# A change to a kernel

A Trainium2 kernel in Tile. Each change is traced through the code before it is run; then its result is given, and at the end why.

## The inputs

From the reference program:

~~~python
D_MODEL = 1024
BATCH = 1
SEQ = 1024
DEPTH = 1
DEC_BATCH = 1
DEC_SEQ = 64
PAST_LEN = 256
CHUNK = 64
N_SB_HEADS = 8
SB_HEAD_DIM = D_MODEL // N_SB_HEADS
D_SB = N_SB_HEADS * SB_HEAD_DIM
SB_BLOCK = 128
N_SG_GROUPS = 4
D_SG = D_MODEL
SG_GROUP_DIM = D_SG // N_SG_GROUPS
SG_CHUNK = 128
N_MEM = 256
N_MEM_HEADS = 4
MEM_HEAD_DIM = D_MODEL // N_MEM_HEADS
D_MEMQ = N_MEM_HEADS * MEM_HEAD_DIM
N_BRANCH = 3
D_FF = -(-8 * D_MODEL // (3 * 256)) * 256
IN_SIZES = (D_SB, D_SB, D_SB, D_SG, D_SG, D_MEMQ)
D_IN = sum(IN_SIZES) + N_BRANCH * D_MODEL
EPS = 1e-6
kernel_name = "stickbreak_gmlp_memory_stream_encoder"
_first_inputs = setup_inputs
_narrow_inputs = setup_inputs
~~~

The reference program's inputs, by name, type and shape:

~~~text
x_prompt: float32 [1, 1024, 1024]
x_sample: float32 [1, 64, 1024]
cache_sb_k: float32 [1, 1, 256, 8, 128]
cache_sb_v: float32 [1, 1, 256, 8, 128]
cache_mem_k: float32 [1, 1, 256, 4, 256]
cache_mem_v: float32 [1, 1, 256, 4, 256]
mem_prompt: float32 [1, 256, 1024]
g_pre_mix: float32 [1, 1024]
w_in: float32 [1, 1024, 9216]
b_gate: float32 [1, 3072]
ln_sg_g: float32 [1, 1024]
ln_sg_b: float32 [1, 1024]
w_spatial: float32 [1, 4, 128, 128]
b_spatial: float32 [1, 4, 128]
g_mem: float32 [1, 1024]
w_mem_kv: float32 [1, 1024, 2048]
w_branch: float32 [1, 3, 1024, 1024]
w_out: float32 [1, 1024, 1024]
g_post_mix: float32 [1, 1024]
g_pre_ffn: float32 [1, 1024]
w_ffn_in: float32 [1, 1024, 5632]
w_ffn_out: float32 [1, 2816, 1024]
g_post_ffn: float32 [1, 1024]
~~~

## The kernel

This version passes the check below. Parts that the changes do not touch are left out, as marked.

~~~python
import math
from contextlib import ExitStack
import concourse.bass as bass
import concourse.tile as tile
from concourse import mybir
from concourse.masks import make_identity
from concourse._compat import with_exitstack
F32 = mybir.dt.float32
F32R = mybir.dt.float32r
AF = mybir.ActivationFunctionType
ALU = mybir.AluOpType
AX = mybir.AxisListType
P = 128
T = 1088
HT = 544
D = 1024
D_FF = 2816
EPS = 1e-6
NSLOT = 40
NSMALL = 11
# ... lines 21 to 33 stand in the diff
OT = 24
SB_GAP = 3
CR_EARLY = 1
CR_NEXT = 3
LA_OUT = 3
LA_MEM = 2
LA_WIN = 2
LA_F1 = 2
# ... lines 42 to 47 stand in the diff
BACKLOG_MEM = 6
BACKLOG_OUT = 10
BACKLOG_END = 6
X_AHEAD = 4
AHEAD = 4
COST = {"pe": (0.0, 0.0), "act": (0.1, 0.00084), "dve": (0.07, 0.00105), "pool": (0.2, 0.0022)}
class Engine:
    def __init__(self, clocks, name, engine):
        self.clocks, self.name, self.engine = clocks, name, engine
    def __getattr__(self, op):
        fn = getattr(self.engine, op)
        def call(*a, **k):
            r = fn(*a, **k)
            rest = list(a) + [v for n, v in k.items() if n not in ("out", "accum_out")]
            outs = [k[n] for n in ("out", "accum_out") if n in k]
            if "out" not in k:
                outs.append(rest.pop(0))
            self.clocks.account(self.name, op, outs, [x for x in rest if hasattr(x, "tensor")])
            return r
        return call
class Clocks:
# ... lines 69 to 72 left out
    def account(self, e, op, outs, ins):
        start = self.t[e]
        for x in ins:
            w = self.wrote.get(x.tensor.name)
            if w:
                start = max(start, w[0] + (0 if w[1] == e else self.LATENCY))
        for x in outs:
            for d in (self.wrote, self.read):
                w = d.get(x.tensor.name)
                if w and w[1] != e:
                    start = max(start, w[0] + self.LATENCY)
        n = max(math.prod(list(x.shape)[1:]) for x in outs + ins) if e != "pe" else math.prod(list(outs[0].shape)[1:])
        if e == "sync":
            self.t[e] = start + 0.45
            nbytes = math.prod(list(outs[0].shape)) * 4
            self.t["bus"] = max(self.t["bus"], start + 1) + nbytes / 360e3
            end = self.t["bus"] + 1
        elif e == "pe":
# ... lines 91 to 107 left out
    def at(self, *tiles):
        return max([self.wrote.get(x.tensor.name, (0,))[0] for x in tiles], default=0) + self.LATENCY
    def done(self, x):
# ... lines 111 to 128 left out
):
    clocks = Clocks()
    clock, at = clocks.t, clocks.at
    nc = Engines(tc.nc, clocks)
    ctx.enter_context(tc.manual_schedule())
    keep = ctx.enter_context(tc.tile_pool(name="keep", bufs=1))
    sm = ctx.enter_context(tc.tile_pool(name="sm", bufs=4))
# ... lines 136 to 139 left out
    def nm(s):
        cnt[0] += 1
        return f"{s}_{cnt[0]}"
    def A(shape, dt=F32, s="a"):
        return arena.tile(shape, dt, tag="s", name=nm(s), bufs=NSLOT)
    def U(shape, dt=F32, s="u"):
        return arena.tile(shape, dt, tag="u", name=nm(s), bufs=NSMALL)
    banks = {"b": [], "t": []}
    def PB():
        t = ps.tile([P, 1024], F32, tag="b", name=nm("pb"), bufs=3)
        banks["b"] = banks["b"][-2:] + [t]
        return t
    def PT():
        t = ps.tile([P, 512], F32, tag="t", name=nm("pt"), bufs=2)
        banks["t"] = banks["t"][-1:] + [t]
        return t
    def psum_free(tag, n=1):
        h = banks[tag]
        return clocks.done(h[n - 1]) if len(h) == (3 if tag == "b" else 2) else 0
    def dtile(shape, s):
        return dram.tile(shape, F32, tag=s, name=s)
# ... lines 161 to 164 left out
    def load(dst, src):
        nc.sync.dma_start(dst, src)
    def store(dst, src):
        nc.sync.dma_start(dst, src)
    def act(out, in_, f=AF.Copy, **kw):
        nc.scalar.activation(out, in_, f, **kw)
    def sub(out, a, b):
        nc.vector.tensor_tensor(out, a, b, op=ALU.subtract)
    def add(out, a, b):
        nc.vector.tensor_tensor(out, a, b, op=ALU.add)
    def mul(out, a, b):
        nc.vector.tensor_tensor(out, a, b, op=ALU.mult)
    def lighter(src, n, cost_dve):
        t = at(src)
        return max(clock["dve"], t) + cost_dve < max(clock["act"], t) + 0.1 + 0.00084 * n
    def split(src, hi, lo):
        n = math.prod(list(src.shape)[1:])
        if src.space == bass.MemoryType.SB and lighter(src, n, DVE_BIAS + 0.07 + 0.00057 * n):
            nc.vector.tensor_copy(hi, src)
        else:
            act(hi, src)
        sub(lo, src, f32(hi))
    def mm3(out, wh, wl, xh, xl, start, stop):
        nc.tensor.matmul(out, lhsT=wh, rhs=xh, start=start, stop=False)
        nc.tensor.matmul(out, lhsT=wh, rhs=xl, start=False, stop=False)
        nc.tensor.matmul(out, lhsT=wl, rhs=xh, start=False, stop=stop)
    def tp(out, in_):
        n = in_.shape[0]
        nc.tensor.transpose(out, in_, ident[:n, :n])
    ident = keep.tile([P, P], F32, tag="ident", name="ident")
    make_identity(tc.nc, ident)
# ... lines 196 to 200 left out
    c_gpm, c_gpf = cols[:, 64:72], cols[:, 72:80]
    ones1 = keep.tile([P, 1], F32, tag="ones1", name="ones1")
    nc.vector.memset(ones1, 1.0)
    memk = [dtile([P, 1024], f"memk{h}") for h in range(4)]
    memv = [dtile([P, 1024], f"memv{h}") for h in range(4)]
    mqT = [[dtile([P, T], f"mqT{r}{p}") for p in "hl"] for r in range(8)]
    qT = [[dtile([P, T], f"qT{r}{p}") for p in "hl"] for r in range(8)]
    kT = [[dtile([P, T], f"kT{r}{p}") for p in "hl"] for r in range(8)]
    vS = [[dtile([P, 1024], f"vS{r}{p}") for p in "hl"] for r in range(8)]
    v8S = [dtile([64, P], f"v8S{r}") for r in range(8)]
    uT = [dtile([P, T], f"uT{r}") for r in range(8)]
# ... lines 212 to 219 stand in the diff
    def later(n, fn, src=()):
        due.append((max([clock[e] for e in ("pe", "act", "dve")]) + 2.5 * n if n else at(*src), fn))
    def tick(all_=False):
        t = max(clock[e] for e in ("pe", "act", "dve"))
        i = 0
        while i < len(due):
            if all_ or due[i][0] <= t:
                due.pop(i)[1]()
            else:
                i += 1
    def stream(*stages):
        st = list(stages)
        streams.append(st)
        return st
    def background(gen, gap, gate=lambda: True):
        last = [clock["pe"]]
        def do():
            last[0] = clock["pe"]
            try:
                next(gen)
                return True
            except StopIteration:
                return False
        stream(("pe", lambda: last[0] + gap if gate() else None, do))
    def go(st):
        again = st[0][2]()
        if again is not True:
            st.pop(0)
        if not st:
            streams[:] = [x for x in streams if x is not st]
        tick()
    def ready(t):
        best, now = None, None
        for st in streams:
            eng, need, _, *rank = st[0]
            rank = rank[0] if rank else 0
            n = need()
            if n is None:
                continue
            if n <= max(clock["pe"], clock[eng]) and clock[eng] <= clock["pe"] + BACK[0]:
                if rank == 0:
                    return st
                if now is None or rank < now[0]:
# ... lines 263 to 267 left out
    def breathe():
        tick()
        while clock["dve"] < clock["pe"] + BACK[0] and clock["act"] < clock["pe"] + BACK[0]:
            st = ready(0)
            if st is None:
                break
            go(st)
    def fill(t):
        while clock["pe"] < t - 0.2:
            st = ready(t - 0.2)
            if st is None:
                break
            go(st)
    def until(cond):
        while not cond():
            st = ready(float("inf"))
            if st is None:
                assert due
                tick(True)
            else:
                go(st)
    def drain():
        until(lambda: not streams)
        while due:
            tick(True)
    raws, wops, steps = [], [], []
    raw_t, wop_t = {}, {}
    nraw, nwop = [0], [0]
    RA = [3]
    LA = [2]
    def get_raw(i):
        return raw_t[i]
# ... lines 300 to 310 left out
        for _ in range(2):
# ... lines 312 to 314 left out
    def wop(fn, *rs):
        wops.append(fn)
        for r in rs:
            first_wop.setdefault(r, len(wops) - 1)
            last_wop[r] = len(wops) - 1
        return len(wops) - 1
    pos = [0]
    def run(n):
        for _ in range(n):
            ws, fn = steps[pos[0]]
            pos[0] += 1
            tiles = [get_wop(w) for w in ws]
# ... lines 327 to 330 left out
        def f():
            r = A([P, nk, 256], F32, "raw")
            w = 256 // len(srcs)
            for i, s in enumerate(srcs):
                load(r[:, :, i * w:(i + 1) * w], s.rearrange("(k p) m -> p k m", p=P))
            return r
        raws.append(f)
        return len(raws) - 1
    def wsplit(src, nk=4):
# ... lines 340 to 342 left out
    X = {}
# ... lines 344 to 346 left out
    PCOL = {"a": (224, 512), "b": (512, 768), "ab": (224, 768)}
    TCOL = {"a": (0, 288), "b": (288, 544), "ab": (0, 544)}
    def strassen_unit(halves, consume, phases=("ab",)):
        r0 = raw_load(halves[0], 4)
        r1 = raw_load(halves[1], 4)
        st = {}
        def blk(i):
# ... lines 354 to 373 left out
        def products(subs):
# ... lines 375 to 400 left out
            def p1(pt):
                v["t1"] = u()
                act(v["t1"], pt)
            def p2(pt):
# ... lines 405 to 407 left out
            def p6(pt):
                v["U2"] = u()
                add(v["U2"], pt, v["t1"])
            def p7(pt):
                v["U3"] = u()
                add(v["U3"], pt, v["U2"])
            def p5(pt):
# ... lines 415 to 417 left out
            def p3(pt):
                add(C(0, 1), pt, v["U4"])
            def p4(pt):
# ... lines 421 to 437 left out
    def conv_pair(parts, xf, halves, evac, post=None, pre=None):
# ... lines 439 to 441 left out
            def f():
                return wsplit(get_raw(rs[i])[:, :, m * P:(m + 1) * P], nk)
            return wop(f, rs[i])
        for m in range(2):
            ws = [mk(i, m) for i in range(len(parts))]
# ... lines 447 to 472 left out
    HALVES = [[(t, s, cols_of(*PCOL[s])) for s in "ab"] for t in range(2)]
    def tile_rows(i):
        if i < 8:
            return [((i % 2) * HT + JCOL[i // 2], P)]
        return [(JCOL[4], 32), (HT + JCOL[4], 32)]
    def segs(i, prompt, sample):
        r = 0
        for t0, n in tile_rows(i):
            a = t0
            while a < t0 + n:
                e = min(t0 + n, 1024) if a < 1024 else t0 + n
                src = prompt[a:e, :] if a < 1024 else sample[a - 1024:e - 1024, :]
                yield src, r, e - a
                r += e - a
                a = e
    def nrows(i):
        return P if i < 8 else 64
    def load_tile(i, prompt, sample, s="xt"):
        t = A([P, D], F32, s)[:nrows(i)]
        for src, r, n in segs(i, prompt, sample):
            load(t[r:r + n, :], src)
        return t
    def rstd_of(ss, n):
        r = sm.tile([P, 1], F32, tag="rstd", name=nm("rstd"), bufs=12)[:ss.shape[0]]
        nc.vector.tensor_scalar(r, ss, 1.0 / n, EPS, op0=ALU.mult, op1=ALU.add)
        nc.gpsimd.tensor_tensor(r, r, mhalf[:ss.shape[0]], op=ALU.pow)
        return r
    def rms_stage(x, d, junk=None):
        def sq():
            xx = d["x"] = x()
            n = xx.shape[0]
            ss = sm.tile([P, 1], F32, tag="ss1", name=nm("ss1"))[:n]
# ... lines 505 to 507 left out
    def scale_stage(get):
        def need():
# ... lines 510 to 521 left out
        src = d["x"]
# ... lines 523 to 537 left out
    def padd(out, a, b):
        nc.gpsimd.tensor_tensor(out, a, b, op=ALU.add)
    def psub(out, a, b):
        nc.gpsimd.tensor_tensor(out, a, b, op=ALU.subtract)
    READY = {}
    def form_stages(j, get, gcol):
# ... lines 544 to 547 left out
        def put(name, src):
            if (name, s) not in READY:
                x_alloc(name, s)
            hi, lo = X[name, s]
            split(src, hi[:, :, c:c + n], lo[:, :, c:c + n])
            READY[name, s] = READY.get((name, s), 0) + n
        def tile_ready(i):
            def need():
# ... lines 556 to 558 left out
        def f0():
# ... lines 560 to 604 left out
    def memkv_pair(h, kv):
        col = kv * D + h * 256
        parts = [([w_mem_kv[0, kh * 512:(kh + 1) * 512, col:col + 256]], 4) for kh in range(2)]
        st = {}
        def evac(m, hi, pt):
            if m == 0:
                st["t"] = U([P, 2, 256], F32, "mkT")
            act(st["t"][:, m, :], pt[:, :256])
            if m == 1:
                stream(("pe", lambda: max(at(st["t"]), psum_free("t")), fin))
        def fin():
# ... lines 616 to 622 left out
            dst = mem_v_prompt if kv else mem_k_prompt
            hl = A([P, 2, 2, 256], F32R, "mhl")
            split(o if kv else t, hl[:, 0], hl[:, 1])
            def put():
                store(dst[0, 0, :, h, :].rearrange("(m p) d -> p m d", p=P), o)
                store((memv if kv else memk)[h], f32(hl).rearrange("p s m d -> p (s m d)"))
# ... lines 629 to 637 left out
    def rows_out(dst, f=None):
# ... lines 639 to 648 left out
        hi = A([P, T], F32R, "rowh")
# ... lines 650 to 696 left out
    def v_out(p):
        def consume(c):
            for m in range(2):
                h = 2 * p + m
                def fin(o, h=h):
                    tm_store(sb_v_prompt, sb_v_sample, h, o)
                    store(v8S[h], o[64:, 8, :])
                    hi, lo = A([P, 1024], F32R, "vrh"), A([P, 1024], F32, "vrl")
# ... lines 705 to 711 left out
    def vg_out(p):
        def consume(c):
            for m in range(2):
                ct = 2 * p + m
                act(c[m], c[m], AF.Gelu_apprx_tanh)
                def fin(o, ct=ct):
                    store(vgS[:8, :, ct * P:(ct + 1) * P].rearrange("t p d -> p t d"), o[:, :8, :])
                    store(vgS[8, :64, ct * P:(ct + 1) * P], o[64:, 8, :])
                transposed(c[m], fin)
        return consume
    COL = {n: i * D for i, n in enumerate(["q", "k", "v", "u", "sv", "mq", "g"])}
# ... lines 723 to 726 left out
    n_win = len(steps) - n_mem
    BR = [2, 1, 0]
    M = {}
    def load_o(b, t, s, gate=lambda: True):
        o0, n = SUBS[s]
        a = t * HT + o0
        for kh in range(2):
            d = {}
            def ld(kh=kh, d=d):
                r = d["r"] = A([P, 4, n], F32, "oraw")
                load(r, osc[b][kh * 4:kh * 4 + 4, :, a:a + n].rearrange("k p n -> p k n"))
            def sp(kh=kh, d=d):
                name = f"B{kh + 1}{t + 1}"
                x_alloc(name, s)
                split(d.pop("r"), *X[name, s])
                READY["o", b, t, s, kh] = True
            yield [("sync", lambda: 0 if b in O_READY and gate() else None, ld), ("act", lambda d=d: at(d["r"]), sp)]
    O_READY = {}
    XR = {}
    def merged_to_x(t):
        a = t * HT
        for s in "ab":
            o0, n = SUBS[s]
            for k2 in range(4):
                if t == 0:
                    XR[s, k2] = (A([P, 2, 2, n], F32R, "Xrh"), A([P, 2, 2, n], F32R, "Xrl"))
# ... lines 753 to 765 stand in the diff
            g = M["g"] = A([P, T], F32, "grow")
            load(g, gsc[b * 8 + 2 * p + m])
        def evac(m, t, pt):
            c = 2 * p + m
            src = pt[:, 224:768]
            if t == 0 and bi == 0:
                M["acc"][c] = A([P, T], F32, "acc")
            dst = M["acc"][c][:, t * HT:(t + 1) * HT]
            g = M["g"][:, t * HT:(t + 1) * HT]
            if bi == 0:
                mul(dst, src, g)
            else:
                mul(g, src, g)
                add(dst, dst, g)
        def post(m, t):
            if p == 3 and m == 1:
                if bi < 2:
                    for s in "ab":
                        for st in load_o(BR[bi + 1], t, s):
                            stream(*st)
                else:
                    merged_to_x(t)
        def xf(k, t, s):
            until(lambda: READY.get(("o", b, t, s, k // 4)))
            return xchunk(k, t, s)
        conv_pair(parts, xf, HALVES, evac, post, pre)
    M["acc"] = {}
    for bi, b in enumerate(BR):
        for p in range(4):
            branch_pair(bi, b, p)
    n_branch = len(steps) - n_mem - n_win
    def post_stages(i, cols_y, rst, res_load, d, gate):
        n = nrows(i)
        def ld():
            d["x"] = res_load()
            d["y"] = cols_y()
        def tr():
            get_y, _ = d.pop("y")
            d["o"] = A([P, D], F32, "o2")[:n]
            for h in range(2):
                pt = PT()[:n]
# ... lines 807 to 812 left out
    def tiles_of(js):
        return [8 for j in js if j == 4] + [2 * j + t for t in range(2) for j in js if j < 4]
    def tile_cols(Y, i, c, pad_n=2):
        a = JCOL[i // 2] - c
        w = 8 // len(Y)
        if i < 8:
            return lambda m: Y[m // w][:, m % w, i % 2, a:a + P], []
        pad = U([P, 8, 64], F32, "ypad")
        for q, y in enumerate(Y):
            act(pad[:, q * w:(q + 1) * w, :].rearrange("p m (t n) -> p m t n", t=2), y[:, :, :, a:a + 32])
        return lambda m: pad[:, m, :], [pad]
    def row_stats(tiles, sq, c, R):
        v = {}
        def cols_():
            for i in tiles:
                a = JCOL[i // 2] - c
                if i < 8:
                    v[i] = sq[:, i % 2, a:a + P]
                else:
                    p = U([P, 2, 32], F32, "sqpad")
                    act(p, sq[:, :, a:a + 32])
                    v[i] = p.rearrange("p t n -> p (t n)")
        stream(("act", lambda: at(sq), cols_),
               ("pe", lambda: max(at(*v.values()), psum_free("t")), lambda: R.update(row_rms(tiles, v))))
    def row_rms(tiles, v):
        r = sm.tile([P, 5], F32, tag="rst5", name=nm("rst5"))
        t = PT()
        for n, i in enumerate(tiles):
            nc.tensor.matmul(t[:nrows(i), n:n + 1], lhsT=v[i], rhs=ones1, start=True, stop=True)
        k = sum(i == 8 for i in tiles)
        for rows, a, b in ((64, 0, k), (P, k, len(tiles))):
            if b > a:
                nc.vector.tensor_scalar(r[:rows, a:b], t[:rows, a:b], 1.0 / D, EPS, op0=ALU.mult, op1=ALU.add)
                nc.gpsimd.tensor_tensor(r[:rows, a:b], r[:rows, a:b], mhalf[:rows].to_broadcast([rows, b - a]),
                                        op=ALU.pow)
        return {i: r[:nrows(i), n:n + 1] for n, i in enumerate(tiles)}
    def mix_tail(js, Y, sq, c):
        H, R = {}, {}
        tiles = tiles_of(js)
        row_stats(tiles, sq, c, R)
        done = [0]
        for n, i in enumerate(tiles):
            d = {}
            st = post_stages(i, lambda i=i: tile_cols(Y, i, c), lambda i=i: R.get(i),
# ... lines 857 to 863 stand in the diff
                k()
                a()
                d.clear()
                H[i] = h
                done[0] += 1
            stream(*st, (e1, n1, sq_))
        for j in js:
            stream(*form_stages(j, lambda i, pop=False: H.pop(i) if pop else H.get(i), c_gffn))
    def out_pair(s, c, n, js, p):
        parts = [([w_out[0, kh * 512:(kh + 1) * 512, p * 256:p * 256 + 256]], 4) for kh in range(2)]
        def evac(m_, hi, pt):
            m = 2 * p + m_
            if m == 0:
                M["Y"] = []
                M["sq"] = A([P, 2, n], F32, "ysum")
            if m % 2 == 0:
                M["Y"].append(A([P, 2, 2, n], F32, "yT"))
            src = pt.rearrange("p (t c) -> p t c", t=2)[:, :, :n] if n > 128 else \
                pt[:, :2 * n].rearrange("p (t c) -> p t c", t=2)
            act(M["Y"][m // 2][:, m % 2], src, scale=c_gpm[:, m:m + 1])
            if m == 0:
                act(M["sq"], src, AF.Square)
            else:
                q = A([P, 2, n], F32, "ysq")
                act(q, src, AF.Square)
                (add if m == 7 else padd)(M["sq"], M["sq"], q)
            if m == 7:
                mix_tail(js, M["Y"], M["sq"], SUBS[s][0] + c)
        if n > 128:
            def xf(k, t, s_):
                hi, lo = XR[s, k // 2]
                return hi[:, k % 2, t, c:c + n], lo[:, k % 2, t, c:c + n]
            conv_pair(parts, xf, [[(t, s, cols_of(512 * t, 512 * t + n)) for t in range(2)]], evac)
        else:
            def xf(k, t, s_):
                hi, lo = XR[s, k // 2]
                return hi[:, k % 2, :, c:c + n], lo[:, k % 2, :, c:c + n]
            conv_pair(parts, xf, [[(0, s, lambda pt: pt[:, :2 * n].rearrange("p (t c) -> p t c", t=2))]], evac)
    for grp in OUT_GROUPS:
# ... lines 903 to 1007 stand in the diff
        s = CR[h] = {}
        s["k"], s["v"] = A([P, 2, 2, 256], F32, "kv"), A([P, 2, 2, 256], F32, "kv")
        cc = s["cc"] = A([P, 2, 2, 256], F32, "cc")
        s["q"] = [(A([P, T], F32, "mqh"), A([P, T], F32, "mql")) for _ in range(2)]
        load(cc[:, 0], cache_mem_k[0, 0, :, h, :].rearrange("(m p) d -> p m d", p=P))
        load(s["k"].rearrange("p s m d -> p (s m d)"), memk[h])
        for dt in range(2):
            for i in range(2):
                load(s["q"][dt][i], mqT[2 * h + dt][i])
        load(s["v"].rearrange("p s m d -> p (s m d)"), memv[h])
        load(cc[:, 1], cache_mem_v[0, 0, :, h, :].rearrange("(m p) d -> p m d", p=P))
        s["q"] = [(f32r(a), f32r(b)) for a, b in s["q"]]
        s["k"], s["v"] = f32r(s["k"]), f32r(s["v"])
    def cross_prep(h):
        s = CR[h]
        t = PT().rearrange("p (d m) -> p d m", d=2)
# ... lines 1024 to 1027 left out
        split(t, s["c"][:, 0], s["c"][:, 1])
        s["o"] = [A([P, T], F32, "mosb") for _ in range(2)]
        s["left"] = 3
    def cross_all():
        scale = 256 ** -0.5
        es, pts, sums = {}, {}, {}
        def sc(h, g):
# ... lines 1035 to 1037 left out
            z = (PB() if g < 2 else PT())[:, :nt * 256].rearrange("p (t m) -> p t m", t=nt)
            for ti in range(nt):
                a = (g * 4 + ti) * P if g < 2 else T - P
                for dt in range(2):
                    qh, ql = s["q"][dt]
                    mm3(z[:, ti, :], qh[:, a:a + P], ql[:, a:a + P], kk[:, 0, dt, :], kk[:, 1, dt, :], dt == 0, dt == 1)
            mx = sm.tile([P, 4], F32, tag="mx", name=nm("mx"))
            sume = sm.tile([P, 4], F32, tag="sume", name=nm("sume"))
            e = A([P, 4, 256], F32, "e")
            nc.vector.tensor_reduce(mx[:, :nt], z, axis=AX.X, op=ALU.max)
            nc.vector.tensor_scalar(mx[:, :nt], mx[:, :nt], -scale, None, op0=ALU.mult)
            for ti in range(nt):
                act(e[:, ti, :], z[:, ti, :], AF.Exp, bias=mx[:, ti:ti + 1], scale=scale,
                    accum_out=sume[:, ti:ti + 1])
# ... lines 1052 to 1058 left out
        def trp(h, g):
            e = es.pop((h, g))
            if g < 2:
# ... lines 1062 to 1065 left out
                hi, lo = A([P, 2, 512], F32R, "pth"), A([P, 2, 512], F32R, "ptl")
# ... lines 1067 to 1075 left out
        def pv(h, g):
            s = CR[h]
            v, cc = s["v"], s["cc"]
            if g < 2:
                hi, lo = pts.pop((h, g))
# ... lines 1081 to 1097 left out
            if s["left"] == 0:
                o = s["o"]
                def put():
                    for dt in range(2):
                        store(osc[2][2 * h + dt], o[dt])
                    if h == 3:
                        O_READY[2] = 0
# ... lines 1105 to 1139 left out
        for _ in range(3):
# ... lines 1141 to 1145 left out
        for _ in range(2):
# ... lines 1147 to 1156 left out
    def sg_norm():
        done = [0]
        for i in range(9):
            n = P if i < 8 else 64
            d = {}
            def ld(i=i, n=n, d=d):
                v = d["v"] = A([P, D], F32, "vt")[:n]
                load(v, vgS[i][:n])
# ... lines 1165 to 1175 left out
            def put(i=i, n=n, d=d):
                store(vgS[i][:n], d["v"])
                done[0] += 1
                if i < 8:
                    d.clear()
# ... lines 1181 to 1196 left out
    def sg_spatial():
        done = [0]
        for ct in range(8):
# ... lines 1200 to 1202 left out
            def ld(ct=ct, sl=sl, d=d):
                v, u = d["v"], d["u"] = A([P, 9, P], F32, "vct"), A([P, T], F32, "urow")
                load(v[:, :8, :], vgS[:8, :, sl].rearrange("t p d -> p t d"))
                load(v[:64, 8, :], vgS[8, :64, sl])
                load(u, uT[ct])
# ... lines 1208 to 1221 left out
            def gate(d=d):
                mul(d["v"], d["v"], d["u"])
            def put(ct=ct, d=d):
                store(osc[1][ct], d["v"])
                d.clear()
                done[0] += 1
                if ct == 7:
                    SG.clear()
                    O_READY[1] = 0
# ... lines 1231 to 1234 left out
    def sb_load(h):
        s = SB[h] = {}
        for n, src, w in (("k", kT, T), ("q", qT, T), ("vv", vS, 1024)):
            pair = []
# ... lines 1239 to 1281 left out
    def sb_all():
        scale = 128 ** -0.5
        masks = sb_masks()
        Ps, As, ATs, osb = {}, {}, {}, {}
        def z(h, b):
# ... lines 1287 to 1291 left out
            for i, c in BATCH[b]:
# ... lines 1293 to 1295 left out
                parts = 1 if Li <= 512 else 2
# ... lines 1297 to 1305 left out
            pr = A([P, 1024], F32, "pr")
# ... lines 1307 to 1314 left out
        def scan(h, b):
            pr, beta = Ps.pop((h, b)), As[h, b]
# ... lines 1317 to 1320 left out
        def trp(h, b):
            a = As.pop((h, b))
            t = PB().rearrange("p (j q) -> p j q", j=8)
            j0 = 0
# ... lines 1325 to 1332 left out
            parts = []
            for i, j0, nb in segs_:
# ... lines 1335 to 1347 left out
                for q in range((nb + 3) // 4):
                    n = min(4, nb - 4 * q)
                    hi, lo = ATs[h, g][q]
# ... lines 1351 to 1355 left out
        def av(h, g):
# ... lines 1357 to 1368 left out
            at = ATs.pop((h, g))
            nb = 2 * g + 2
            for j in range(nb):
                hi, lo = at[j // 4]
                mm3(pt[:, :256], vh[:, j, :], vl[:, j, :], hi[:, j % 4, :], lo[:, j % 4, :], j == 0, j == nb - 1)
            act(osb[h][:, g * 256:(g + 1) * 256], pt[:, :256])
            if g == 3:
                o = osb.pop(h)
                del SB[h]
                def put():
                    store(osc[0][h], o)
                    if h == 7:
                        O_READY[0] = 0
# ... lines 1382 to 1438 left out
        stream(rms_stage(lambda j=j: mt[j], d), scale_stage(lambda d=d: d if "r" in d else None),
               ("pe", lambda d=d: max(at(d["x"]), psum_free("t")) if "cols" in READY else None, fm))
    until(lambda: not any(st[0][0] == "act" for st in streams))
    pt = PT()
# ... lines 1443 to 1447 left out
    H, N = {}, {}
    for n, i in enumerate([0, 1, 2, 3, 8, 4, 5, 6, 7]):
        def ld(i=i):
            H[i] = load_tile(i, x_prompt[0], x_sample[0])
# ... lines 1452 to 1460 left out
    RA[0] = 2
# ... lines 1462 to 1466 left out
    RA[0] = 3
# ... lines 1468 to 1475 left out
    p0 = pos[0]
    stream(("sync", lambda: 0 if pos[0] > p0 else None, lambda: cross_load(0)),
           ("sync", lambda: 0 if pos[0] > p0 + CR_NEXT else None, lambda: cross_load(1)),
           ("pe", lambda: max(at(CR[0]["cc"]), psum_free("t")), lambda: cross_prep(0)))
    run(7 + CR_EARLY)
    BACK[0] = BACKLOG_ATT
    def other():
        sb_load(0)
        for _ in range(4):
# ... lines 1485 to 1489 left out
    until(lambda: 1 in CR and "c" in CR[0])
    for n, _ in enumerate(cross_all()):
# ... lines 1492 to 1494 left out
    while "z_done" not in SB:
        next(ot)
        breathe()
    background(ot, SB_GAP)
    BACK[0] = BACKLOG
    LA[0] = LA_BR
    run(n_branch)
    M["acc"].clear()
    READY.clear()
    LA[0] = LA_OUT
    BACK[0] = BACKLOG_OUT
    run(n_out)
    XR.clear()
    LA[0] = LA_F1
    run(7 * len(FIRST))
    LA[0] = LA_FIN
# ... lines 1511 to 1521 stand in the diff
        'g_pre_mix', 'w_in', 'b_gate', 'ln_sg_g', 'ln_sg_b', 'w_spatial', 'b_spatial', 'g_mem', 'w_mem_kv',
        'w_branch', 'w_out', 'g_post_mix', 'g_pre_ffn', 'w_ffn_in', 'w_ffn_out', 'g_post_ffn']
_OUTS = [((1, 1024, 1024), 'float32'), ((1, 64, 1024), 'float32'),
         ((1, 1, 1024, 8, 128), 'float32'), ((1, 1, 1024, 8, 128), 'float32'),
         ((1, 1, 256, 4, 256), 'float32'), ((1, 1, 256, 4, 256), 'float32'),
         ((1, 1, 64, 8, 128), 'float32'), ((1, 1, 64, 8, 128), 'float32'),
         ((1, 1, 64, 1024), 'float32')]
def kernel(**inputs):
    import numpy as _np
    import concourse.bacc as _bacc
    import concourse.tile as _tile
# ... lines 1533 to 1536 left out
    for name in _INS:
        a = _np.ascontiguousarray(inputs[name])
        arrays[f"in_{name}_dram"] = a
        args.append(nc.dram_tensor(f"in_{name}_dram", a.shape, _mybir.dt.from_np(a.dtype), kind="ExternalInput").ap())
    for i, (shape, dtype) in enumerate(_OUTS):
        dt = _mybir.dt.from_np(_np.dtype(dtype))
        args.append(nc.dram_tensor(f"out_{i}_dram", shape, dt, kind="ExternalOutput").ap())
# ... lines 1544 to 1546 left out
    return tuple(r.results[0][f"out_{i}_dram"] for i in range(len(_OUTS)))
~~~

## The check

Each version is built for the chip and then run in the instruction-level simulator with its race detector on. The run must end, and the outputs must be finite and agree with the reference within bounds. A version can fail by a data race, a semaphore race, a deadlock, NaN or inf, wrong values, a read of memory that it has not written, or a refusal by the build. The simulator fills memory that was never written with NaN and refuses most reads of bytes that still belong to an earlier tile. Tile gives a tile its slot at its first write; tiles of one tag take their slots in the order in which the code first writes them, while other ready work may be reordered; a deadlock over slots is found when the kernel is built. The race detector takes semaphore waits and drains, with what follows from them, as order. Queue order serves between TensorE's matmuls and transposes, except in the row-tile case below; on another engine it does not order a compute instruction's write after an earlier compute instruction's read, whatever the distance. It also counts as data races, when nothing orders them, two engines on one PSUM bank and 32-partition quadrant, reads included; two matmuls from different row tiles of one tiling mode into one bank and quadrant; and two Pool instructions in which different Q7 cores both read or both write the same 16 partitions, the cores being counted from each operand's start partition. A wait on an engine's compute instruction covers its earlier compute instructions. Most reads of SBUF or PSUM bytes last written under another tensor's name are refused, padding included.

## Change 1, to the kernel above

~~~diff
--- before.py
+++ after.py
@@ -21,13 +21,10 @@
 SUBS = {"a": (0, 288), "b": (288, 256)}
 JCOL = [0, 128, 288, 416, 256]
 OUT_GROUPS = [("a", 0, 288, [0, 1, 4]), ("b", 0, 256, [2, 3])]
-FGROUPS = [6, 6, 5, 5]
 SB_LAG = 3
 DVE_BIAS = 0
 G_BIAS = 1
-G2_BIAS = 9
 PE_COL = 0.000417
-PADD = [6, 6, 6]
 LA_FIRST = 2
 O_GAP = 1
 O_FIRST = 43
@@ -42,6 +39,8 @@
 FIRST = ("a", "b")
 LA_FIN = 2
 LA_END = 4
+RA_END = 2
+FA_GATE = [1, 1, 2, 2, 3, 3, 4, 4, 4, 5, 5, 6, 6, 6, 7, 7, 8, 8, 9, 9, 10, 10, 4]
 LA_BR = 4
 BACKLOG = 3
 BACKLOG_ATT = 1000
@@ -212,8 +211,10 @@
     vgS = dtile([9, P, D], "vgS")
     gsc = [dtile([P, T], f"gsc{r}") for r in range(24)]
     osc = [dtile([8, P, T], f"osc{i}") for i in range(3)]
-    x2sc = [dtile([P, D], f"x2sc{t}") for t in range(9)]
-    actS = [dtile([P, T], f"actS{f}") for f in range(22)]
+    x2sc = dtile([T, D], "x2sc")
+    actS = [dtile([P, 1024], f"actS{f}") for f in range(22)]
+    sS = [dtile([P, 11, 64], f"sS{h}") for h in range(2)]
+    tS = [[dtile([P, 512], f"tS{i}_{k}") for k in range(11)] for i in range(2)]
     due = []
     streams = []
     BACK = [BACKLOG_MEM]
@@ -753,13 +754,6 @@
                 hi, lo = XR[s, k2]
                 for k in range(2):
                     split(M["acc"][2 * k2 + k][:, a + o0:a + o0 + n], hi[:, k, t, :], lo[:, k, t, :])
-    GROUPS = [(0, 256, [0, 1]), (256, 160, [2, 4]), (416, 128, [3])]
-    def halves_of(row, g):
-        c, n, _ = GROUPS[g]
-        return row.rearrange("p (t n) -> p t n", t=2)[:, :, c:c + n]
-    def group_out(pt, g):
-        n = GROUPS[g][1]
-        return pt[:, :2 * n].rearrange("p (t n) -> p t n", t=2)
     def branch_pair(bi, b, p):
         parts = [([w_branch[0, b, kh * 512:(kh + 1) * 512, p * 256:p * 256 + 256]], 4) for kh in range(2)]
         def pre(m):
@@ -857,7 +851,12 @@
                              lambda i=i: load_tile(i, x_prompt[0], x_sample[0], "xres"), d,
                              lambda n=n: n < done[0] + AHEAD)
             def keep_x2(i=i, d=d):
-                later(0, lambda o=d["o"]: store(x2sc[i][:nrows(i)], o), [d["o"]])
+                def put(o=d["o"]):
+                    r = 0
+                    for t0, n in tile_rows(i):
+                        store(x2sc[t0:t0 + n], o[r:r + n])
+                        r += n
+                later(0, put, [d["o"]])
             h = {}
             e1, n1, a = rms_stage(lambda d=d: d["o"], h, lambda d=d: d["x"])
             def sq_(a=a, k=keep_x2, d=d, h=h, i=i):
@@ -903,105 +902,299 @@
         for p in range(4):
             out_pair(*grp, p)
     n_out = len(steps) - n_mem - n_win - n_branch
+    STORED = set()
     def ffn_in_unit(f, phases):
         ca, cb = f * P, D_FF + f * P
         halves = [[w_ffn_in[0, kh * 512:(kh + 1) * 512, ca:ca + P], w_ffn_in[0, kh * 512:(kh + 1) * 512, cb:cb + P]]
                   for kh in range(2)]
         def consume(c):
+            def put():
+                store(actS[f], c[0][:, :1024])
+                store(sS[f // 11][:, f % 11], c[0][:, 1024:])
+                STORED.add(f)
             act(c[0], c[0], AF.Silu)
             mul(c[0], c[0], c[1])
-            later(0, lambda: store(actS[f], c[0]), [c[0]])
+            later(0, put, [c[0]])
         strassen_unit(halves, consume, phases)
     for f in range(22):
         ffn_in_unit(f, FIRST if f == 0 else ("ab",))
     n_fin = len(steps) - n_mem - n_win - n_branch - n_out
-    ACT = {}
-    def load_act(f, gate=lambda: True):
-        d = {}
-        def ld():
-            d["r"] = A([P, T], F32, "actr")
-            load(d["r"], actS[f])
-        def sp():
-            hi, lo = A([P, T], F32R, "acth"), A([P, T], F32R, "actl")
-            split(d.pop("r"), hi, lo)
-            ACT[f] = (hi, lo)
-        stream(("sync", lambda: 0 if gate() else None, ld), ("act", lambda: at(d["r"]), sp))
-    f0 = 0
-    fgs = []
-    for ng in FGROUPS:
-        fgs.append(list(range(f0, f0 + ng)))
-        f0 += ng
-    def fout_pair(gi, p, g):
-        fs = fgs[gi]
-        n0 = (len(fs) + 1) // 2
-        pr = [(fs[0], n0), (fs[0] + n0, len(fs) - n0)]
-        parts = [([w_ffn_out[0, a * P:(a + n) * P, p * 256:p * 256 + 256]], n) for a, n in pr]
-        def get(f):
-            until(lambda: f in ACT)
-            return ACT[f]
-        def xf(k, t, s):
-            hi, lo = get(fs[k])
-            a = t * HT + SUBS[s][0]
-            return hi[:, a:a + SUBS[s][1]], lo[:, a:a + SUBS[s][1]]
-        def evac(m_, hi, pt):
-            m = 2 * p + m_
-            if g is None:
-                if gi == 0 and hi == 0:
-                    M["yacc"][m] = A([P, T], F32, "yacc")
-                dst = M["yacc"][m][:, hi * HT:(hi + 1) * HT]
-                if gi == 0:
-                    nc.vector.tensor_copy(dst, pt[:, 224:768])
-                else:
-                    add(dst, dst, pt[:, 224:768])
+    NK = 11
+    FO = {}
+    def fo_src(blk, k):
+        return FO[blk, k // 2 if k < NK - 1 else -1][:, k % 2 if k < NK - 1 else blk[1]]
+    def fout_load(p1):
+        order = [(t, h, q) for t, h, qs in ((0, 0, range(5)), (0, None, [5]), (0, 1, range(5)), (1, 1, range(5)),
+                                            (1, None, [5]), (1, 0, range(5))) for q in qs]
+        for n, (t, h, q) in enumerate(order):
+            d = {}
+            def ld(i, t=t, h=h, q=q, d=d):
+                if i == 0:
+                    d["x"] = A([P, 2, 512], F32, "fa")
+                x = d["x"]
+                f = h * NK + 2 * q + i if q < 5 else i * NK + NK - 1
+                load(x[:, i], actS[f][:, t * 512:t * 512 + 512])
+                if q == 5:
+                    FO[(t, i), -1] = x
+                elif i == 1:
+                    FO[(t, h), q] = x
+            def stored(i, n=n, h=h, q=q):
+                f = h * NK + 2 * q + i if q < 5 else i * NK + NK - 1
+                return 0 if pos[0] >= p1 + FA_GATE[n] and f in STORED else None
+            stage = [("sync", lambda i=i, s=stored: s(i), lambda i=i, ld=ld: ld(i)) for i in range(2)]
+            if t == 1 and h != 1:
+                def s1(q=q):
+                    if q < 5:
+                        x = FO[(1, 0), q]
+                        padd(x, x, FO[(1, 1), q])
+                    else:
+                        x = FO[(1, 0), -1]
+                        padd(x[:, 0], x[:, 0], x[:, 1])
+                    FO["s1", q] = True
+                stage.append(("pool", lambda q=q: at(FO[(1, 0), q if q < 5 else -1]) if q == 5 or ((1, 1), q) in FO else None,
+                              s1))
+            stream(*stage)
+        def lds():
+            FO["sr"] = [A([P, NK, 64], F32, "fsr") for _ in range(2)]
+            for h in range(2):
+                load(FO["sr"][h], sS[h])
+        def sps():
+            big = [A([P, 8, 2, 64], F32R, "fs") for _ in range(2)]
+            small = A([P, 2, 3, 2, 64], F32R, "fs")
+            for h in range(2):
+                q = FO["s", h] = (big[h], small[:, h])
+                for i, (a, n) in enumerate(((0, 8), (8, 3))):
+                    split(FO["sr"][h][:, a:a + n], q[i][:, :n, 0], q[i][:, :n, 1])
+            del FO["sr"]
+        stream(("sync", lambda: 0 if pos[0] >= p1 + FA_GATE[-1] and len(STORED) == 22 else None, lds),
+               ("act", lambda: at(*FO["sr"]), sps))
+    def fout_begin():
+        sel = FO["sel"] = U([P, 2, 64], F32, "sel")
+        for i in range(2):
+            add(sel[:, i], ident[:, :64], ident[:, 64:])
+    def w_raw(k, c, n=512):
+        def f():
+            r = U([P, n], F32, "fw")
+            load(r, w_ffn_out[0, k * P:(k + 1) * P, c:c + n])
+            return r
+        raws.append(f)
+        return len(raws) - 1
+    def t_raw(i, k):
+        def f():
+            r = U([P, 512], F32, "fw")
+            load(r, tS[i][k])
+            return r
+        raws.append(f)
+        return len(raws) - 1
+    def fsplit(src):
+        t = A([P, 2, 512], F32R, "fop")
+        split(src, t[:, 0], t[:, 1])
+        return t
+    def fout_ops(name, k):
+        B = {"11": lambda: w_raw(k, 0), "12": lambda: w_raw(k, 512), "21": lambda: w_raw(NK + k, 0),
+             "22": lambda: w_raw(NK + k, 512)}
+        r = [x() for x in {"p1": [B["11"]], "p2": [B["21"]], "p6": [B["12"], B["11"], B["22"]],
+                           "p7": [B["22"], B["12"]], "p5": [lambda: t_raw(0, k)], "p3": [B["22"]],
+                           "p4": [B["21"], lambda: t_raw(1, k)]}[name]]
+        def w():
+            x = [get_raw(i) for i in r]
+            if name == "p6":
+                psub(x[0], x[0], x[1])
+                sub(x[2], x[2], x[0])
+                later(0, lambda: store(tS[0][k], x[0]), [x[0]])
+                later(0, lambda: store(tS[1][k], x[2]), [x[2]])
+                return fsplit(x[2])
+            if name == "p7":
+                sub(x[0], x[0], x[1])
+            elif name == "p4":
+                psub(x[0], x[0], x[1])
+            return fsplit(x[0])
+        def a():
+            def src(t, h):
+                until(lambda: ((t, h), k // 2 if k < NK - 1 else -1) in FO)
+                return fo_src((t, h), k)
+            if name in ("p1", "p2", "p4", "p5"):
+                return fsplit(src(*{"p1": (0, 0), "p2": (0, 1), "p4": (1, 1), "p5": (1, 0)}[name]))
+            if name == "p6":
+                until(lambda: ("s1", k // 2) in FO)
+                x = src(0, 0)
+                sub(x, src(1, 0), x)
+                return fsplit(x)
+            if name == "p7":
+                x = U([P, 512], F32, "fs3")
+                psub(x, src(1, 1), src(0, 0))
+                return fsplit(x)
+            x = src(0, 1)
+            psub(x, x, src(0, 0))
+            return fsplit(x)
+        return wop(w, *r), wop(a)
+    SAMPLE = {"p1": (0, True, True), "p2": (1, True, True), "p5": (0, True, False), "p3": (1, False, True)}
+    def fout_mm(pt, a, w, jp, js, k):
+        for j in js:
+            mm3(pt[:, (j % 2) * 512:(j % 2) * 512 + 512], a[:, 0, j * P:(j + 1) * P], a[:, 1, j * P:(j + 1) * P],
+                w[:, 0], w[:, 1], k == 0, k == NK - 1)
+    def fout_sample(name, w, k):
+        h, first, last = SAMPLE[name]
+        if k == 0 and first:
+            FO["e"] = PT()
+        s = FO["s", h][k // 8][:, k % 8].rearrange("p i n -> p (i n)")
+        for i in range(2):
+            nc.tensor.matmul(FO["e"], lhsT=s, rhs=w[:, i], start=first and k == 0 and i == 0,
+                             stop=last and k == NK - 1 and i == 1)
+        if k == NK - 1 and last:
+            e = FO.pop("e")
+            if name == "p1":
+                FO["y"] = A([P, 2, 512], F32, "ys")
+                act(FO["y"][:, 0], e)
+            elif name == "p2":
+                FO["y1"] = U([P, 512], F32, "ys1")
+                add(FO["y1"], e, FO["y"][:, 0])
             else:
-                dst = halves_of(M["yacc"][m], g)
-                n = GROUPS[g][1]
-                add(dst, dst, group_out(pt, g))
-                sq = A([P, 2, n], F32, "ysq")
-                act(sq, dst, AF.Square)
-                if lighter(sq, 2 * n, G2_BIAS + 0.07 + 0.00114 * n):
-                    nc.vector.tensor_scalar(dst, dst, c_gpf[:, m:m + 1], None, op0=ALU.mult)
-                else:
-                    act(dst, dst, scale=c_gpf[:, m:m + 1])
-                if m == 0:
-                    M["sq"] = sq
-                else:
-                    (padd if m < PADD[g] else add)(M["sq"], M["sq"], sq)
-                if m == 7:
-                    ffn_tail(GROUPS[g][2], M.pop("sq"), GROUPS[g][0])
-        def post(m_, hi):
-            m = 2 * p + m_
-            if gi + 1 < len(fgs) and hi == 1 and m < len(fgs[gi + 1]):
-                load_act(fgs[gi + 1][m])
-        if g is None:
-            conv_pair(parts, xf, HALVES, evac, post)
-        else:
-            conv_pair(parts, lambda k, t, s: tuple(halves_of(r, g) for r in get(fs[k])),
-                      [[(0, "", lambda pt: group_out(pt, g))]], evac)
-    def ffn_tail(js, sq, c):
-        R = {}
-        tiles = tiles_of(js)
-        done = [0]
-        Y = [M["yacc"][m].rearrange("p (o t n) -> p o t n", o=1, t=2) for m in range(8)]
-        row_stats(tiles, sq, c, R)
-        for n, i in enumerate(tiles):
-            def res(i=i):
-                t = A([P, D], F32, "x2r")[:nrows(i)]
-                load(t, x2sc[i][:nrows(i)])
-                return t
-            d = {}
-            def put(i=i, d=d):
-                done[0] += 1
-                for dst, r, nr in segs(i, y_prompt[0], y_sample[0]):
-                    store(dst, d["o"][r:r + nr, :])
-                d.clear()
-            stream(*post_stages(i, lambda i=i: tile_cols(Y, i, 0), lambda i=i: R.get(i), res, d,
-                                lambda n=n: n < done[0] + AHEAD), ("sync", lambda d=d: at(d["o"]), put))
-    M["yacc"] = {}
-    for gi in range(len(fgs)):
-        for g in range(3) if gi == len(fgs) - 1 else (None,):
-            for p in range(4):
-                fout_pair(gi, p, g)
+                add(FO["y"][:, 1], e, FO["y"][:, 0])
+                sample_out()
+    def sample_out():
+        def do():
+            y = [FO["y1"], FO["y"][:, 1]]
+            pt = PB()
+            for i in range(2):
+                nc.tensor.matmul(pt[:, i * 512:(i + 1) * 512], lhsT=FO["sel"].rearrange("p i n -> p (i n)"), rhs=y[i],
+                                 start=True, stop=True)
+            c = A([P, 2, 512], F32, "yc")
+            act(c[:64], pt[:64].rearrange("p (i n) -> p i n", i=2))
+            for i in range(2):
+                square(8, i, c[:64, i])
+                mul(c[:64, i], c[:64, i], FO["g"][:64, i * 512:(i + 1) * 512])
+        stream(("pe", lambda: max(at(FO["y"], FO["y1"]), psum_free("b")), do))
+    SQ, RES = {}, {}
+    def square(j, m, src):
+        n = src.shape[0]
+        ss = sm.tile([P, 1], F32, tag="ssf", name=nm("ssf"), bufs=18)[:n]
+        act(U([P, 512], F32, "junk")[:n], src, AF.Square, accum_out=ss)
+        SQ.setdefault(j, {})[m] = (ss, src)
+        if len(SQ[j]) == 2:
+            s0, s1 = SQ[j][0][0], SQ[j][1][0]
+            add(s0, s0, s1)
+            SQ[j]["r"] = rstd_of(s0, D)
+            n_ = n
+            def ld():
+                x = RES[j] = A([P, D], F32, "x2r")[:n_]
+                load(x, x2sc[j * P:j * P + n_])
+            def put(m):
+                src = SQ[j][m][1]
+                x = RES[j][:, m * 512:(m + 1) * 512]
+                nc.vector.scalar_tensor_tensor(x, src, SQ[j]["r"], x, op0=ALU.mult, op1=ALU.add)
+            def out(m):
+                x = RES[j][:, m * 512:(m + 1) * 512]
+                store(y_prompt[0][j * P:(j + 1) * P, m * 512:(m + 1) * 512] if j < 8 else
+                      y_sample[0][:, m * 512:(m + 1) * 512], x)
+            need = ("dve", lambda: max(at(RES[j], SQ[j]["r"]), at(SQ[j][0][1], SQ[j][1][1])))
+            st = [x for m in range(2) for x in ((*need, lambda m=m: put(m)),
+                                                ("sync", lambda: at(RES[j]), lambda m=m: out(m)))]
+            if j in RES:
+                stream(*st)
+            else:
+                stream(("sync", lambda: 0, ld), *st)
+    def res_early(j):
+        x = RES[j] = A([P, D], F32, "x2r")
+        load(x, x2sc[j * P:j * P + P])
+    def scaled(j0, m, c, eng):
+        for i in range(2):
+            square(j0 + i, m, c[:, i])
+        g = FO["g"][:, m * 512:(m + 1) * 512]
+        for i in range(2):
+            eng(c[:, i], c[:, i], g)
+    def pmul(out, a, b):
+        nc.gpsimd.tensor_tensor(out, a, b, op=ALU.mult)
+    def pair(pt):
+        return pt.rearrange("p (i n) -> p i n", i=2)
+    def fout_post(name, jp, pt):
+        def new(key):
+            FO[key, jp] = A([P, 2, 512], F32, key)
+            return FO[key, jp]
+        src = pair(pt)
+        if name == "p1":
+            act(new("t1"), src)
+        elif name == "p2":
+            c = new("C11")
+            add(c, src, FO["t1", jp])
+            scaled(2 * jp, 0, c, pmul)
+        elif name == "p6":
+            t = FO["t1", jp]
+            add(t, src, t)
+        elif name == "p7":
+            add(new("U3"), src, FO["t1", jp])
+        elif name == "p5":
+            c = new("C22")
+            add(c, src, FO["U3", jp])
+            t = FO["t1", jp]
+            add(t, src, t)
+            scaled(4 + 2 * jp, 1, c, pmul)
+        elif name == "p3":
+            t = FO.pop(("t1", jp))
+            add(t, src, t)
+            scaled(2 * jp, 1, t, mul)
+    def last_tile(j, pt):
+        u = FO["U3", j // 2][:, j % 2]
+        add(u, pt[:, (j % 2) * 512:(j % 2) * 512 + 512], u)
+        square(4 + j, 0, u)
+        mul(u, u, FO["g"][:, :512])
+    def fout_step(name, k):
+        ws = fout_ops(name, k)
+        def f(tiles):
+            w, a = tiles
+            if name == "p1" and k == 0:
+                FO["g"] = A([P, D], F32, "gpf")
+                load(FO["g"], g_post_ffn.to_broadcast([P, D]))
+            for jp in range(2):
+                if k == 0:
+                    fill(psum_free("b"))
+                    FO["pt", jp] = PB()
+                pt = FO["pt", jp]
+                fill(at(w, a))
+                fout_mm(pt, a, w, jp, (2 * jp, 2 * jp + 1), k)
+                if k == NK - 1:
+                    fout_post(name, jp, pt)
+                breathe()
+            if name in SAMPLE:
+                until(lambda: ("s", 1) in FO)
+                fout_sample(name, w, k)
+        steps.append((ws, f))
+    def fout_last():
+        kept = []
+        def first(k, ws):
+            def f(tiles):
+                w, a = tiles
+                kept.append((w, a))
+                if k == 0:
+                    fill(psum_free("b"))
+                    FO["pt", 0] = PB()
+                fill(at(w, a))
+                fout_mm(FO["pt", 0], a, w, 0, (0, 1), k)
+                breathe()
+                if k == NK - 1:
+                    for j in range(2):
+                        last_tile(j, FO["pt", 0])
+            steps.append((ws, f))
+        def rest(j):
+            def f(tiles):
+                if j == 2:
+                    fill(psum_free("b"))
+                    FO["pt", 1] = PB()
+                res_early(4 + j)
+                for k, (w, a) in enumerate(kept):
+                    fout_mm(FO["pt", 1], a, w, 1, (j,), k)
+                    if k % 3 == 2:
+                        breathe()
+                last_tile(j, FO["pt", 1])
+            steps.append(([], f))
+        for k in range(NK):
+            first(k, fout_ops("p4", k))
+        for j in (2, 3):
+            rest(j)
+    for name in ("p1", "p2", "p6", "p7", "p5", "p3"):
+        for k in range(NK):
+            fout_step(name, k)
+    fout_last()
     n_fout = len(steps) - n_mem - n_win - n_branch - n_out - n_fin
     CR = {}
     def cross_load(h):
@@ -1511,11 +1704,11 @@
     run(n_fin - 7 * len(FIRST) - 7)
     BACK[0] = BACKLOG_END
     p1 = pos[0]
-    for n, f in enumerate(fgs[0]):
-        load_act(f, lambda n=n: pos[0] > p1 + n)
+    fout_load(p1)
     run(7)
     LA[0] = LA_END
-    drain()
+    RA[0] = RA_END
+    fout_begin()
     run(n_fout)
     drain()
 _INS = ['x_prompt', 'x_sample', 'cache_sb_k', 'cache_sb_v', 'cache_mem_k', 'cache_mem_v', 'mem_prompt',
~~~

### Trace

1. Hunks in order.
 - Constants: `FGROUPS`, `G2_BIAS` and `PADD` go; `RA_END` and `FA_GATE` come.
 - DRAM: `x2sc` becomes one [1088,1024] tile; `actS` becomes [P,1024]; `sS` (2) and `tS` (2×11) are new.
 - `GROUPS`, `halves_of` and `group_out` go.
 - `keep_x2` stores by token row.
 - `ffn_in_unit.consume` stores to `actS` and `sS`, and records `STORED`.
 - The FFN output becomes a seven-product Strassen over tokens × f, using arena tags "s" (40) and "u" (11), PSUM "b" (3×2 banks) and "t" (2 banks), and `sm` tag "ssf" (18).
 - Driver: `load_act` becomes `fout_load`; the middle `drain()` goes; `fout_begin` comes.

2. `x2sc` rows. `tile_rows(0)` gives (0,128), `tile_rows(1)` gives (544,128), and `tile_rows(8)` gives (256,32) and (800,32). Starts 0, 128, 256+32=288 and 416 in each 544 half cover all 544 rows. The reads `x2sc[j * P:j * P + n_]` take 0..1023 for j=0..7 and 1024..1087 for j=8 with n=64. Every byte is written under this name, and the stores precede these reads in program order, so Tile orders the loads after them.

3. `actS` and `sS`. The row `c[0]` is in token order (the removed reader split it as `(t n)` with t=2). Columns 0..1023 go to `actS[f]`; the last 64 go to `sS[f // 11][:, f % 11]`. Can a load be issued before its store? `f in STORED` is set after both stores are emitted, and the sample load asks for `len(STORED) == 22`. Closed.

4. Load order. `order` has 5+1+5+5+1+5=22 entries, and `FA_GATE` has 23, the last for the sample. For q=5, i=0 loads f=10 and i=1 loads f=21 into one tile, and `fo_src` at k=10 picks `[:, blk[1]]`: right. For q=0, h=1 they are f=11 and 12. Could `until` spin on a gate? The largest gate is p1+10. The first need of (0,0) comes by lookahead near p1+6 against gates 1 to 3; ("s1",q) is needed for p6, by lookahead about 20 steps later. No spin follows.

5. Algebra. A11=(0,0), A12=(0,1), A21=(1,0), A22=(1,1). The Pool stage makes S1=A21+A22 in place. p6: `sub(x, src(1, 0), x)` gives S2=S1−A11 in A11's tile, after p1 has split it. p7: A22−S2=A11−A21=S3. p3: A12−S2=S4, after p2 used A12. Weights: T1=B12−B11, T2=B22−T1, T3=B22−B12, and p4 takes B21−T2.
 Outputs: C11=t1+p2; t1+=p6 (U2); U3=U2+p7; C22=U3+p5; t1+=p5 (U4); C12=U4+p3; C21=U3+A22(B21−T2). These are the Winograd identities with p4's sign folded in.

6. Sample rows. lhsT holds hi in columns 0..63 and lo in 64..127, with rhs hi and then lo; `sel` adds the halves. p1 gives y0=a1·B11, p2 adds to a2·B21. p5 opens a group with a1·T1 and p3 closes it with a2·B22; adding y0 gives a1·B12+a2·B22. The bank of `FO["e"]` is held from p5 to p3. Does another `PT` come between? The printed FFN code has none, and tag "t" has a second slot. No other group starts in that bank, so `first_mm`, which by the Trainium skill's PSUM page clears bits over its bank, spoils nothing.

7. PSUM "b". Each `PB` spans two banks; j%2 gives each accumulation its own bank, started at k=0 and stopped at k=10. The new pt for jp=0 takes the third slot; that for jp=1 waits for the old jp=0 evacuation, already emitted. In `rest(3)` TensorE writes bank 1 while `last_tile(2)` read bank 0; these are different banks, and Tile tracks the tile.

8. Slots in "s". Does holding tiles in `FO` keep their slots? The removed `ACT` dict kept 22×2=44 tiles beside 8 `yacc`, above 40, so release follows the last access, not the Python reference.
 End of p7: 22 fa, 3 fs, g, ys, 2 t1, 2 C11, 2 U3 = 33, plus 2 current and 4 lookahead `fop` = 39. It fits. At p5's end (1,0) has freed five before C22's two come.
 p4's end: 22 kept, 2 U3, 2 C22 and g are 27. If every earlier output were still pending: 2 C11, 2 t1, 5 x2r, ys and yc add 11, giving 38; one more fa tile gives 39. Below 40 again. The hand-over from the last FFN-in unit rests on left-out code, and the gates stagger it.

9. Slots in "u" (11; [P,512], 2048 bytes, fits). Lasting: `sel`, and `ys1` from p2 to p3. In p6 there are three current raws, a few ahead, and x[0], x[2] until their stores. Those stores are due at the write time, and `breathe` ticks twice per step of 24 matmuls, so about one step stays pending: about 9 or 10. The lookahead body is left out. The `tS` loads for p5 come eleven steps after the last p6 store, so no load precedes its store.

10. Tail. `square` reads the unscaled tile; the g multiply follows in program order; `put` runs later from a stream, so it takes the scaled tile times rstd plus the residual. `ssf` needs 9×2=18 with 18 buffers. All Pool operands are in SBUF and start at partition 0. `scalar_tensor_tensor` inputs start at partition 0, one quadrant. The matmul of `sel` with y is plain fp32 on both sides. `g_post_ffn.to_broadcast([P, D])` repeats only a DMA source, and the Trainium skill's DMA page allows a source to repeat.

11. SBUF space. Slot shapes stay within existing ones ([P,9,P] is larger); growth is the small `ssf` tag. The total cannot be formed from the printed lines.

12. Forecast: no printed line leads to a fault. The riskiest new access is the slot demand of tag "s" at p7's end, 39 of 40, closed by the (1,0) tiles freeing through p5 before `new("C22")`. What doubt remains is a slot deadlock at the hand-over or in p6's raws.

Verdict before the run: it passes the check (chance of passing: 73 in 100).

### Result

The version passed the check.

## Why change 1 passed

A near version produced NaN or inf:

~~~text
NonfiniteError: actS21_219 has 65536 nan elements, 100%
~~~

From that version to this one (the hunks that bear on the fault; one other is left out):

~~~diff
--- before.py
+++ after.py
@@ -903,4 +903,5 @@
             out_pair(*grp, p)
     n_out = len(steps) - n_mem - n_win - n_branch
+    STORED = set()
     def ffn_in_unit(f, phases):
         ca, cb = f * P, D_FF + f * P
@@ -908,7 +909,11 @@
                   for kh in range(2)]
         def consume(c):
+            def put():
+                store(actS[f], c[0][:, :1024])
+                store(sS[f // 11][:, f % 11], c[0][:, 1024:])
+                STORED.add(f)
             act(c[0], c[0], AF.Silu)
             mul(c[0], c[0], c[1])
-            later(0, lambda: (store(actS[f], c[0][:, :1024]), store(sS[f // 11][:, f % 11], c[0][:, 1024:])), [c[0]])
+            later(0, put, [c[0]])
         strassen_unit(halves, consume, phases)
     for f in range(22):
@@ -923,14 +928,19 @@
                                             (1, None, [5]), (1, 0, range(5))) for q in qs]
         for n, (t, h, q) in enumerate(order):
-            def ld(t=t, h=h, q=q):
-                x = A([P, 2, 512], F32, "fa")
-                for i in range(2):
-                    f = h * NK + 2 * q + i if q < 5 else i * NK + NK - 1
-                    load(x[:, i], actS[f][:, t * 512:t * 512 + 512])
-                if q < 5:
+            d = {}
+            def ld(i, t=t, h=h, q=q, d=d):
+                if i == 0:
+                    d["x"] = A([P, 2, 512], F32, "fa")
+                x = d["x"]
+                f = h * NK + 2 * q + i if q < 5 else i * NK + NK - 1
+                load(x[:, i], actS[f][:, t * 512:t * 512 + 512])
+                if q == 5:
+                    FO[(t, i), -1] = x
+                elif i == 1:
                     FO[(t, h), q] = x
-                else:
-                    FO[(t, 0), -1] = FO[(t, 1), -1] = x
-            stage = [("sync", lambda n=n: 0 if pos[0] >= p1 + FA_GATE[n] else None, ld)]
+            def stored(i, n=n, h=h, q=q):
+                f = h * NK + 2 * q + i if q < 5 else i * NK + NK - 1
+                return 0 if pos[0] >= p1 + FA_GATE[n] and f in STORED else None
+            stage = [("sync", lambda i=i, s=stored: s(i), lambda i=i, ld=ld: ld(i)) for i in range(2)]
             if t == 1 and h != 1:
                 def s1(q=q):
@@ -956,5 +967,5 @@
                     split(FO["sr"][h][:, a:a + n], q[i][:, :n, 0], q[i][:, :n, 1])
             del FO["sr"]
-        stream(("sync", lambda: 0 if pos[0] >= p1 + FA_GATE[-1] else None, lds),
+        stream(("sync", lambda: 0 if pos[0] >= p1 + FA_GATE[-1] and len(STORED) == 22 else None, lds),
                ("act", lambda: at(*FO["sr"]), sps))
     def fout_begin():
~~~

The easiest place to break is the early load of the FFN activations. `fout_load(p1)` is called before the last `run(7)`, which holds the seven steps of the final FFN-in unit. In `order`, entry 5 comes from `(0, None, [5])`; its `i=1` load reads `actS[21]`, and `FA_GATE[5]` is 3. That position passes while the unit for f=21 is under way, and the unit's store is emitted only through `later(0, put, [c[0]])` after its products. Tile orders a load only after writes already emitted, so a load emitted first reads unwritten DRAM.

The line that holds is `return 0 if pos[0] >= p1 + FA_GATE[n] and f in STORED else None`. `STORED.add(f)` comes after both stores inside `put`. If a consumer needs the tile sooner, `until` runs the due items with `tick(True)`, so the put can still happen.

The near version tested only `pos[0] >= p1 + FA_GATE[n]`. Its message names `actS21` with 65536 NaN elements, which is 128 × 512, one `t * 512` half of that tile. Entry 5 is the likely reader, since the other entry that reads `actS[21]`, entry 16, has gate 8. The sample load had the same gap at gate 4, closed by `len(STORED) == 22`. The rule comes from the code and the NaN fill of unwritten memory.

On a chip. No chip run of this version is shown, and a pass in the simulator leaves that open.

The trace in hindsight. Step 3 decided it: it asked whether a load could be issued before its store and closed that with `f in STORED`, the guard the near version lacked. It did not work out that entry 5 asks for f=21 at gate 3, inside the last seven steps. Step 4 tested only the position half of the gate for a spin; the `STORED` half closes through `tick(True)` in `until`.

Step 9 is false at "twice per step of 24 matmuls": two `jp`, two `js` and three matmuls in `mm3` make 12 in a p6 step.

Step 8's count for p4's end leaves out the `x2r` tiles of j=4 to 7, which `square` and `res_early` take while the 22 kept tiles are still in use. With them its case of every earlier output pending comes to 42, not below 40, so that bound did not rule out a slot deadlock.

Steps 8 and 9 rested on the left-out lookahead code for their slot totals. The pass settles the doubts about a slot deadlock at the hand-over and in p6's raws.

To carry over. When loads of a DRAM scratch tensor are started ahead on a step counter while its stores are deferred, check for each index that the store has been emitted before the load, since a position gate alone does not show it.
